# A change to a kernel

A Trainium2 kernel in Tile. Each change is traced through the code before it is run; then its result is given, and at the end why.

## The inputs

From the reference program:

~~~python
D_MODEL = 1024
BATCH = 1
SEQ = 512
DEPTH = 1
HEAD_DIM = 64
ATTN_HEADS = 8
DILATION_GROUPS = ((128, 1), (512, 4), (2048, 16))
N_GROUPS = len(DILATION_GROUPS)
ATTN_WIDTH = ATTN_HEADS * HEAD_DIM
QKV_WIDTH = N_GROUPS * ATTN_WIDTH
BLOCK = 128
ROPE_THETA = 10000.0
NEG_INF = -1e30
SSM_GROUP = 16
SSM_GROUPS = 32
SSM_WIDTH = SSM_GROUP * SSM_GROUPS
SSM_STATE = 64
DT_MIN = 1e-3
DT_MAX = 1e-1
N_BRANCH = 2
IN_WIDTH = 3 * QKV_WIDTH + SSM_WIDTH + N_BRANCH * D_MODEL
D_FF = -(-(8 * D_MODEL) // (3 * 256)) * 256
DN_ALPHA = (2.0 * DEPTH) ** 0.25
DN_BETA = (8.0 * DEPTH) ** -0.25
LN_EPS = 1e-5
kernel_name = "dilated_attn_s5_gated_hybrid_deepnorm"
~~~

The reference program's inputs, by name, type and shape:

~~~text
x: float32 [1, 512, 1024]
w_in: float32 [1, 1024, 7168]
b_gate: float32 [1, 2, 1024]
w_attn_br: float32 [1, 512, 1024]
w_ssm_br: float32 [1, 512, 1024]
w_out: float32 [1, 1024, 1024]
ssm_a_re: float32 [1, 32, 64]
ssm_a_im: float32 [1, 32, 64]
ssm_log_dt: float32 [1, 32]
ssm_b_re: float32 [1, 32, 64, 16]
ssm_b_im: float32 [1, 32, 64, 16]
ssm_c_re: float32 [1, 32, 16, 64]
ssm_c_im: float32 [1, 32, 16, 64]
ssm_d: float32 [1, 512]
w_glu: float32 [1, 512, 1024]
ln1_g: float32 [1, 1024]
ln1_b: float32 [1, 1024]
w_ff_gate: float32 [1, 1024, 2816]
w_ff_up: float32 [1, 1024, 2816]
w_ff_down: float32 [1, 2816, 1024]
ln2_g: float32 [1, 1024]
ln2_b: float32 [1, 1024]
~~~

## The kernel

This version passes the check below. Parts that the changes do not touch are left out, as marked.

~~~python
import math
from contextlib import ExitStack
import numpy as np
import concourse.bass as bass
import concourse.tile as tile
from concourse import mybir
F32 = mybir.dt.float32
F32R = mybir.dt.float32r
I32 = mybir.dt.int32
AF = mybir.ActivationFunctionType
ALU = mybir.AluOpType
P = 128
S = 512
D = 1024
KT = D // P
NTT = S // P
DFF = 2816
NFF = DFF // P
NH = 8
NPAIR = 4
NG = 32
NGP = 16
ALPHA = 2.0 ** 0.25
EPS = 1e-5
RND = 12582912.0
NEG = -1e30
AHEAD = 100
NLAST = 4
UNIT_U = 0
UNIT_QKV = 2
UNIT_GATE = 20
N_IN_UNITS = 28
def emit(ctx, tc, i, out, probe=None):
    nc = tc.nc
    pe, dve, act, pool, sp = nc.tensor, nc.vector, nc.scalar, nc.gpsimd, nc.sync
    cp = ctx.enter_context(tc.tile_pool(name="cp", bufs=1))
    wp = ctx.enter_context(tc.tile_pool(name="wp", bufs=2))
    ap_ = ctx.enter_context(tc.tile_pool(name="ap_", bufs=4))
    ps = ctx.enter_context(tc.tile_pool(name="ps", bufs=8, space=bass.MemoryType.PSUM))
    dr = ctx.enter_context(tc.tile_pool(name="dr", bufs=1, space=bass.MemoryType.DRAM))
    def bank(name):
        return ps.tile([P, 512], F32, tag="bank", name=name)
    def split(hi, lo, src, scale=None):
        if scale is None:
            act.copy(hi, src)
            dve.tensor_tensor(lo, src, hi.bitcast(F32), op=ALU.subtract)
        else:
            act.mul(hi, src, scale)
            dve.scalar_tensor_tensor(lo, src, scale, hi.bitcast(F32), op0=ALU.mult, op1=ALU.subtract)
    def weights(src, shape, name, slot=None):
        raw = wp.tile([P, 2048], F32, tag="wraw", name=f"{name}_raw")
        sp.dma_start(raw, src)
        k, c = shape
        res = []
        for u in range(2):
            if slot is None:
                hi = wp.tile([P, 1024], F32R, tag="whi", name=f"{name}_hi{u}", bufs=3)
                lo = wp.tile([P, 1024], F32R, tag="wlo", name=f"{name}_lo{u}", bufs=3)
            else:
                hl = slot(f"{name}_{u}", F32R)
                hi, lo = hl[:, 0:1024], hl[:, 1024:2048]
            with tc.high_priority(AHEAD):
                split(hi, lo, raw[:, 1024 * u : 1024 * (u + 1)])
            res.append((hi.rearrange("p (k c) -> p k c", k=k), lo.rearrange("p (k c) -> p k c", k=k)))
        return res
    def mm3(dst, a, b, first, last):
        pe.matmul(dst, a[0], b[0], start=first, stop=False)
        pe.matmul(dst, a[0], b[1], start=False, stop=False)
        pe.matmul(dst, a[1], b[0], start=False, stop=last)
    def act_pair(name):
        hi = [ap_.tile([P, 4, 512], F32R, tag="act", name=f"{name}_hi{j}") for j in range(2)]
        lo = [ap_.tile([P, 4, 512], F32R, tag="act", name=f"{name}_lo{j}") for j in range(2)]
        return hi, lo
    def kslice(pair, k, cols=slice(None)):
        return pair[0][k // 4][:, k % 4, cols], pair[1][k // 4][:, k % 4, cols]
    pa_ctx = ExitStack()
    pa = pa_ctx.enter_context(tc.tile_pool(name="pa", bufs=1))
    at = pa_ctx.enter_context(tc.tile_pool(name="at", bufs=2))
    def big(name, dt=F32):
        return pa.tile([P, 2048], dt, tag="big", name=name, bufs=9)
    def gat(name, dt=F32):
        return pa.tile([P, 2048], dt, tag="gat", name=name, bufs=4)
    warm = at.tile([P, 512], F32, tag="tv", name="warm")
    pool.memset(warm, 0.0)
    wb_ = bank("warm_b")
    for _ in range(5):
        pe.matmul(wb_, warm[:, 0:P], warm, start=True, stop=True)
    ident = cp.tile([P, P], F32, name="ident")
    xr = [wp.tile([P, 2048], F32, tag="wraw", name=f"x_raw{j}") for j in range(2)]
    xp = act_pair("x")
    small = pa.tile([P, 3, NGP], F32, name="small")
    act.dma_start(small, i["ssm_small"])
    wu0_raw = big("wu0_raw")
    for q in range(4):
        cs = slice(1024 * (q % 2), 1024 * (q % 2) + 1024)
        sp.dma_start(xr[q // 2][:, cs], i["xT"][:, 1024 * q : 1024 * q + 1024])
        if q < 2:
            act.dma_start(wu0_raw[:, cs], i["w_in"][UNIT_U][:, cs])
    wu0 = []
    for q in range(4):
        for e in range(2):
            k = 2 * q + e
            split(xp[0][k // 4][:, k % 4, :], xp[1][k // 4][:, k % 4, :], xr[q // 2][:, 512 * (k % 4) : 512 * (k % 4) + 512])
        if q < 2:
            hi = wp.tile([P, 1024], F32R, tag="whi", name=f"wu0_hi{q}", bufs=3)
            lo = wp.tile([P, 1024], F32R, tag="wlo", name=f"wu0_lo{q}", bufs=3)
            split(hi, lo, wu0_raw[:, 1024 * q : 1024 * (q + 1)])
            wu0.append(tuple(z.rearrange("p (k c) -> p k c", k=8) for z in (hi, lo)))
    rope = pa.tile([P, 2, 512], F32, name="rope")
    masks = pa.tile([P, 2, 256], F32, name="masks")
    bgate = pa.tile([P, 16], F32, name="bgate")
    prep = gat("prep")
    sm = prep[:, 0:1024].rearrange("p (a r e) -> p a r e", a=2, r=2)
    zt = prep[:, 1024:2048]
    dmat = pa.tile([P, 8, 16], F32, name="dmat")
    sp.dma_start(sm, i["ssm_bc"])
    sp.dma_start(dmat, i["dmat"])
    sp.dma_start(bgate, i["bgate"])
    sp.dma_start(ident, i["ident"])
    sp.dma_start(rope, i["rope"])
    sp.dma_start(masks, i["masks"])
    dve.tensor_scalar(bgate, bgate, 0.5, None, op0=ALU.mult)
    t16s = pa.tile([P, 12, NGP], F32, name="t16s")
    n16 = iter(range(12))
    def t16():
        return t16s[:, next(n16), :]
    def ts(o, a, s1, op0, s2=None, op1=None):
        if s2 is None:
            dve.tensor_scalar(o, a, s1, None, op0=op0)
        else:
            dve.tensor_scalar(o, a, s1, s2, op0=op0, op1=op1)
    def stt(o, a, s1, b, op0, op1):
        dve.scalar_tensor_tensor(o, a, s1, b, op0=op0, op1=op1)
    def tt(o, a, b, op):
        dve.tensor_tensor(o, a, b, op=op)
    def nearest(o, a, scale):
        ts(o, a, scale, ALU.mult)
        ts(o, o, RND, ALU.add)
        ts(o, o, RND, ALU.subtract)
    w0, w1, w2, w3, w4, w5 = (t16() for _ in range(6))
    wi = t16().bitcast(I32)
    def exp16(o, a):
        ts(w0, a, -160.0, ALU.max, 140.0, ALU.min)
# ... lines 144 to 190 left out
    are, aim, ldt = (small[:, j, :] for j in range(3))
    dtt, er, cr, ci, den = (t16() for _ in range(5))
    pw = pa.tile([P, 2, NGP, 9], F32, name="pw")
    pwr = pa.tile([P, 2, NGP, 8], F32, name="pwr")
    a8 = pa.tile([P, 2, NGP, 8], F32, name="a8")
# ... lines 196 to 219 left out
    tt(ci, ci, den, ALU.mult)
    def cmul(eng, dst_r, dst_i, ar, ai, br, bi, tmp, negi=False):
        eng.tensor_tensor(dst_r, ar, br, op=ALU.mult)
        eng.tensor_tensor(tmp, ai, bi, op=ALU.mult)
        eng.tensor_tensor(dst_r, dst_r, tmp, op=ALU.subtract)
        eng.tensor_tensor(dst_i, ar, bi, op=ALU.mult)
        eng.tensor_tensor(tmp, ai, br, op=ALU.mult)
        eng.tensor_tensor(dst_i, dst_i, tmp, op=ALU.add)
    def bc(a, n):
        return a.unsqueeze(2).broadcast_to([P, NGP, n])
    ptmp = pa.tile([P, NGP, 4], F32, name="ptmp")
    def powers(t, n0, base):
        s = slice(n0 + 1, 2 * n0 + 1)
        lim = min(t.shape[3], 2 * n0 + 1)
        s = slice(n0 + 1, lim)
        m = lim - n0 - 1
        cmul(dve, t[:, 0, :, s], t[:, 1, :, s], t[:, 0, :, 1 : m + 1], t[:, 1, :, 1 : m + 1],
             bc(t[:, 0, :, n0], m), bc(t[:, 1, :, n0], m), ptmp[:, :, :m])
    for n0 in (1, 2, 4):
        powers(pw, n0, None)
    dve.tensor_copy(a8[:, :, :, 1], pw[:, :, :, 8])
    for n0 in (1, 2, 4):
        powers(a8, n0, None)
    for j in range(8):
        dve.tensor_copy(pwr[:, :, :, j], pw[:, :, :, 8 - j])
    a64 = pa.tile([P, 2, NGP], F32, name="a64")
    cmul(dve, a64[:, 0], a64[:, 1], a8[:, 0, :, 7], a8[:, 1, :, 7], a8[:, 0, :, 1], a8[:, 1, :, 1], ptmp[:, :, 0])
    bb = pa.tile([P, 2, NGP, 16], F32, name="bb")
    btmp = zt[:, 0:256].rearrange("p (g h) -> p g h", g=NGP)
    b_raw = sm[:, 0].rearrange("p r (g h) -> p r g h", h=16)
    c_raw = sm[:, 1].rearrange("p r (g h) -> p r g h", h=16)
    cmul(pool, bb[:, 0], bb[:, 1], bc(cr, 16), bc(ci, 16), b_raw[:, 0], b_raw[:, 1], btmp)
    pwn = pa.tile([P, NGP, 8], F32, name="pwn")
    ts(pwn, pw[:, 1, :, 0:8], -1.0, ALU.mult)
    def outer(eng, dst, a, b, bn, gh, neg):
        nq = 1 if eng is pool else 2
        for q in range(nq):
            n = 8 // nq
            gs = slice(8 * gh + n * q, 8 * gh + n * (q + 1))
            ds = slice(n * q, n * (q + 1))
            sh = [P, n, 8, 16]
            if nq == 1:
                z = zt
            else:
                z = at.tile([P, 512], F32, tag="tv", name=f"z{gh}{q}{int(neg)}")
            z = z.rearrange("p (g j h) -> p g j h", g=n, j=8)
            ar, ai = (a[:, r, gs].unsqueeze(2).broadcast_to(sh) for r in range(2))
            br, bi = (b[:, r, gs, 0:8].unsqueeze(3).broadcast_to(sh) for r in range(2))
            dre, dim = dst[:, ds, 0], dst[:, ds, 1]
            eng.tensor_tensor(dre, ar, br, op=ALU.mult)
            eng.tensor_tensor(z, ai, bi, op=ALU.mult)
            eng.tensor_tensor(dre, dre, z, op=ALU.subtract)
            if neg:
                bm = bn[:, gs, 0:8].unsqueeze(3).broadcast_to(sh)
                eng.tensor_tensor(dim, ar, bm, op=ALU.mult)
            else:
                eng.tensor_tensor(dim, ar, bi, op=ALU.mult)
            eng.tensor_tensor(z, ai, br, op=ALU.mult)
            eng.tensor_tensor(dim, dim, z, op=ALU.subtract if neg else ALU.add)
    pmT = [None, None]
    zss = [None, None]
    ca = [None, None]
    def make_zs(gh):
        zss[gh] = gat(f"zs{gh}").rearrange("p (g r j h) -> p g r j h", g=8, r=2, j=8)
        outer((pool, dve)[gh], zss[gh], bb, pwr, None, gh, False)
    def make_ca(gh):
        t = gat(f"ca{gh}").rearrange("p (g r j h) -> p g r j h", g=8, r=2, j=8)
        outer((pool, dve)[gh], t, c_raw, pw, pwn, gh, True)
        ca[gh] = t.rearrange("p g r j h -> p g r (j h)")
    def make_pm(gh):
        pmT[gh] = big(f"pmT{gh}").rearrange("p (g r m) -> p g r m", g=8, r=2)
        zf = zss[gh].rearrange("p g r j h -> p (g r) (j h)")
        pf = pmT[gh].rearrange("p g r m -> p (g r m)")
        for q in range(4):
            b = bank(f"pt{gh}{q}")
            for e in range(4):
                pe.transpose(b[:, 128 * e : 128 * e + 128], zf[:, 4 * q + e, :], ident)
            act.copy(pf[:, 512 * q : 512 * (q + 1)], b)
    kdr = dr.tile([NG, 16, 240], F32, name="kdr")
    tm = [None, None]
    def make_k():
        zer = pa.tile([16, 1, 112], F32, name="zer")
        pool.memset(zer, 0.0)
        sp.dma_start(kdr.rearrange("g h e -> h g e")[:, :, 0:112], zer.broadcast_to([16, NG, 112]))
        ksb = big("ksb")[:, 0:1024].rearrange("p (a e) -> p a e", a=8)
        for q2 in range(2):
            b = bank(f"kb{q2}")
            for gq in range(4 * q2, 4 * q2 + 4):
                for q in range(4):
                    g = 4 * gq + q
                    gp, par = g // 2, g % 2
                    rows = slice(64 * par, 64 * par + 64)
                    for r in range(2):
                        pe.matmul(b[32 * q : 32 * q + 16, 128 * (gq % 4) : 128 * (gq % 4) + 128],
                                  bb[rows, r, gp, :], ca[gp // 8][rows, gp % 8, r, :],
                                  start=(r == 0), stop=(r == 1), tile_position=(64 * par, 32 * q))
            for q in range(4):
                rows = slice(32 * q, 32 * q + 16)
                act.copy(ksb[rows, 4 * q2 : 4 * q2 + 4, :], b[rows].rearrange("p (g e) -> p g e", g=4))
        for q in range(4):
            rows = slice(32 * q, 32 * q + 16)
            dve.tensor_tensor(ksb[rows, :, 0:16], ksb[rows, :, 0:16], dmat[rows], op=ALU.add)
            sp.dma_start(kdr.rearrange("(a q) h e -> q h a e", q=4)[q][:, :, 112:240], ksb[rows])
        for j in range(2):
            tm[j] = big(f"tm{j}").rearrange("p (g m) -> p g m", g=16)
        for j in range(8):
            for h in range(2):
                sp.dma_start(tm[h][16 * j : 16 * j + 16],
                             kdr.rearrange("g h e -> h g e")[:, 16 * h : 16 * h + 16, 16 * (7 - j) : 16 * (7 - j) + 128])
    def proj_unit(idx, name):
        return weights(i["w_in"][idx], (8, 128), name)
    def proj_tile(w, c, name):
        b = bank(name)
        for k in range(KT):
            mm3(b, (w[c][0][:, k, :], w[c][1][:, k, :]), kslice(xp, k), k == 0, k == KT - 1)
        return b
    udr = dr.tile([512, 512], F32, name="udr")
    ydr = dr.tile([512, 512], F32, name="ydr")
    ssm = {}
    def u_tile(w, un, c):
        if un == 0:
            if c == 1:
                return
            ssm["usb"] = big("usb").rearrange("p (q t) -> p q t", q=4)
            bs = [bank(f"pu0{e}") for e in range(2)]
            for kh in range(2):
                for e in range(2):
                    for k in range(4 * kh, 4 * kh + 4):
                        mm3(bs[e], (wu0[e][0][:, k, :], wu0[e][1][:, k, :]), kslice(xp, k), k == 0, k == KT - 1)
            for e in range(2):
                act.copy(ssm["usb"][:, e, :].rearrange("p (j c) -> p c j", j=8),
                         bs[e].rearrange("p (c j) -> p c j", j=8))
            return
        usb = ssm["usb"]
        b = proj_tile(w, c, f"pu{un}{c}")
        act.copy(usb[:, 2 * un + c, :].rearrange("p (j c) -> p c j", j=8),
                 b.rearrange("p (c j) -> p c j", j=8))
        if un == 1 and c == 1:
            sp.dma_start(udr.rearrange("(q p) t -> p q t", p=P), usb)
            ssm["ut"] = big("ut").rearrange("p (g c) -> p g c", g=NG)
            for j in range(8):
                sp.dma_start(ssm["ut"][16 * j : 16 * j + 16],
                             udr.rearrange("(g h) (j c) -> j h g c", h=16, j=8)[j])
    def state_inputs():
        ut = ssm["ut"]
        sst = big("sst").rearrange("p (r g c) -> p r g c", r=2, g=NGP)
        for r in range(2):
            for hf in range(2):
                b = bank(f"sb{r}{hf}")
                for gp in range(8 * hf, 8 * hf + 8):
                    for par in range(2):
                        pe.matmul(b[64 * par : 64 * par + 64, 64 * (gp % 8) : 64 * (gp % 8) + 64],
                                  pmT[hf][:, gp % 8, r, 64 * par : 64 * par + 64], ut[:, 2 * gp + par, :],
                                  start=True, stop=True)
                act.copy(sst[:, r, 8 * hf : 8 * hf + 8, :], b.rearrange("p (g c) -> p g c", g=8))
        sv = sst.rearrange("p r g (b s) -> p r g b s", s=8)
        c1, c2 = (zt[:, 256 * j : 256 * (j + 1)].rearrange("p (r g b) -> p r g b", r=2, g=NGP) for j in range(2))
        sh3 = [P, NGP, 8]
        m_r, m_i = (a8[:, r, :, 1].unsqueeze(2).broadcast_to(sh3) for r in range(2))
        for s in range(1, 8):
            lr, li = sv[:, 0, :, :, s - 1], sv[:, 1, :, :, s - 1]
            nr, ni = sv[:, 0, :, :, s], sv[:, 1, :, :, s]
            pool.tensor_tensor(c1[:, 0], lr, m_r, op=ALU.mult)
            pool.tensor_tensor(c1[:, 1], li, m_r, op=ALU.mult)
            pool.tensor_tensor(c2[:, 0], li, m_i, op=ALU.mult)
            pool.tensor_tensor(c2[:, 1], lr, m_i, op=ALU.mult)
            pool.tensor_tensor(nr, nr, c1[:, 0], op=ALU.add)
            pool.tensor_tensor(nr, nr, c2[:, 0], op=ALU.subtract)
            pool.tensor_tensor(ni, ni, c1[:, 1], op=ALU.add)
            pool.tensor_tensor(ni, ni, c2[:, 1], op=ALU.add)
        gx = pwr.rearrange("p r g j -> p r (g j)").rearrange("p r (b g) -> p r b g", g=NGP)
        pool.memset(gx[:, :, 0, :], 0.0)
        pool.tensor_copy(gx[:, :, 1, :], sv[:, :, :, 0, 7])
        e1 = pa.tile([P, 2, NGP], F32, name="e1")
        for b in range(1, 7):
            cmul(pool, gx[:, 0, b + 1], gx[:, 1, b + 1], gx[:, 0, b], gx[:, 1, b], a64[:, 0], a64[:, 1], e1[:, 0])
            pool.tensor_tensor(gx[:, :, b + 1, :], gx[:, :, b + 1, :], sv[:, :, :, b, 7], op=ALU.add)
        hst = gat("hst").rearrange("p (r g b s) -> p r g b s", r=2, g=NGP, b=8)
        hsh = [P, NGP, 8, 8]
        gr, gi = (gx[:, r].rearrange("p b g -> p g b").unsqueeze(3).broadcast_to(hsh) for r in range(2))
        qr, qi = (a8[:, r].unsqueeze(2).broadcast_to(hsh) for r in range(2))
        cmul(pool, hst[:, 0], hst[:, 1], gr, gi, qr, qi, zt.rearrange("p (g b s) -> p g b s", g=NGP, b=8))
        for r in range(2):
            pool.tensor_tensor(hst[:, r, :, :, 1:8], hst[:, r, :, :, 1:8], sv[:, r, :, :, 0:7], op=ALU.add)
        hf_ = hst.rearrange("p r g b s -> p r g (b s)")
        ssm["hf"] = hst.rearrange("p r g b s -> p r g (b s)")
    def ssm_out(q):
        if q == 0:
            ssm["ysb"] = big("ysb").rearrange("p (g c) -> p g c", g=NG)
        ysb, ut, hf_ = ssm["ysb"], ssm["ut"], ssm["hf"]
        b = bank(f"yb{q}")
        half, par = q // 2, q % 2
        rows = slice(64 * par, 64 * par + 64)
        for gl in range(8):
            g = 2 * (8 * half + gl) + par
            pe.matmul(b[:, 64 * gl : 64 * gl + 64], tm[g // 16][:, g % 16, :], ut[:, g, :],
                      start=(gl == 0), stop=False)
        for gl in range(8):
            gp = 8 * half + gl
            for r in range(2):
                pe.matmul(b[:, 64 * gl : 64 * gl + 64], ca[half][rows, gl, r, :], hf_[rows, r, gp, :],
                          start=False, stop=(r == 1 and gl == 7))
        y2 = at.tile([P, 512], F32, tag="sw", name=f"y2_{q}")
        act.square(y2, b)
        ts(y2, y2, 0.044715, ALU.mult, 1.0, ALU.add)
        tt(y2, y2, b, ALU.mult)
        act.activation(y2, y2, AF.Tanh, scale=math.sqrt(2.0 / math.pi))
        stt(ysb.rearrange("p (f g a) c -> p f a g c", f=2, a=2)[:, half, par],
            y2.rearrange("p (g c) -> p g c", g=8), 1.0, b.rearrange("p (g c) -> p g c", g=8), ALU.add, ALU.mult)
        if q == 3:
            yv = ydr.rearrange("(g h) (i c) -> i h g c", h=16, i=8)
            for j in range(8):
                sp.dma_start(yv[j], ysb[16 * j : 16 * j + 16])
            ssm["ych"] = big("ych")
            sp.dma_start(ssm["ych"].rearrange("p (q t) -> p q t", q=4), ydr.rearrange("(q p) t -> p q t", p=P))
    st = [pa.tile([P, 2, 4, NH], F32, name=f"st{j}") for j in range(2)]
    oa = [big(f"oa{j}").rearrange("p (q t) -> p q t", q=4) for j in range(2)]
    def qk_tile(dv, w, c, g, hp, name):
        b = proj_tile(w, c, f"p{name}{hp}")
        sw = at.tile([P, 512], F32, tag="sw", name=f"sw{name}{hp}")
        cq = at.tile([P, 512], F32, tag="cq", name=f"cq{name}{hp}")
        dve.stream_shuffle(sw, b, list(range(16, 32)) + list(range(16)))
        tt(cq, b, rope[:, 0, :], ALU.mult)
        (dve if g < 2 else pool).tensor_tensor(sw, sw, rope[:, 1, :], op=ALU.mult)
        if g == 0:
            tt(dv[:, hp, :], cq, sw, ALU.add)
        else:
            tt(dv[:, hp, :].rearrange("p (r n) -> p n r", r=4), cq.rearrange("p (n r) -> p n r", r=4),
               sw.rearrange("p (n r) -> p n r", r=4), ALU.add)
    def v_tile(dv, w, un, tt2, g, name):
        b = bank(f"p{name}{un}{tt2}")
        for th in range(2):
            tb = 2 * tt2 + th
            for k in range(KT):
                xh, xl = kslice(xp, k)
                if g == 0:
                    xh, xl = (z[:, 128 * tb : 128 * tb + 128] for z in (xh, xl))
                else:
                    xh, xl = (z.rearrange("p (n r) -> p r n", r=4)[:, tb, :] for z in (xh, xl))
                mm3(b[:, 256 * th : 256 * th + 256], (xh, xl),
                    (w[k // 4][0][:, k % 4, :], w[k // 4][1][:, k % 4, :]), k == 0, k == KT - 1)
        act.copy(dv[:, 2 * tt2 : 2 * tt2 + 2, 256 * un : 256 * un + 256], b.rearrange("p (b c) -> p b c", b=2))
    units = {}
    def attn_keys(kind, blk):
        if kind == 0:
            return [(qkv[0], kb) for kb in range(max(blk - 1, 0), blk + 1)]
        return [(qkv[1], blk), (qkv[2], blk)]
    def attn_scores(kind, h, b2):
        hp, hh = h // 2, h % 2
        rows = slice(64 * hh, 64 * hh + 64)
        sb = bank(f"s{kind}{h}{b2}")
        pts = []
# ... lines 472 to 489 left out
        for blk, ks, n, so, mk in pts:
            sx = at.tile([P, 256], F32, tag="sx", name=f"sx{kind}{h}{blk}")
            pt = at.tile([P, 256], F32, tag="pt", name=f"pt{kind}{h}{blk}")
# ... lines 493 to 497 left out
    def attn_turn(kind, h, b2):
# ... lines 499 to 504 left out
        tv = at.tile([P, 512], F32, tag="tv", name=f"tv{kind}{h}{b2}")
# ... lines 506 to 510 left out
        units[kind, h, b2] = pts, tv
    def attn_values(kind, h, b2):
        hp, hh = h // 2, h % 2
        pts, tv = units.pop((kind, h, b2))
# ... lines 515 to 526 left out
    def merge_stats():
        sel = at.tile([8, NPAIR, P], F32, tag="sw", name="sel")
# ... lines 529 to 531 left out
        for kind in range(2):
# ... lines 533 to 541 left out
        mg = at.tile([8, 512], F32, tag="sw", name="mg")
        zg = at.tile([8, 512], F32, tag="cq", name="zg")
        tt(mg, sts[0][0], sts[1][0], ALU.min)
        for kind in range(2):
# ... lines 546 to 550 left out
        selr = at.tile([8, NPAIR, P], F32R, tag="tv", name="selr")
# ... lines 552 to 554 left out
        for kind in range(2):
            tt(sts[kind][0], sts[kind][0], zg, ALU.mult)
            split(whl[kind][0], whl[kind][1], sts[kind][0])
        merged.update(sel=selr, w=whl)
        for n in ("h", "l"):
            merged[n] = big(f"at{n}", F32R).rearrange("p (q t) -> p q t", q=4)
    def merge_pair(hp):
        wb = [bank(f"wb{hp}{k}") for k in range(2)]
        for kind in range(2):
            for e in range(2):
                pe.matmul(wb[kind], merged["sel"][:, hp, :], merged["w"][kind][e], start=(e == 0), stop=(e == 1))
        tt(oa[0][:, hp, :], oa[0][:, hp, :], wb[0], ALU.mult)
        a1 = at.tile([P, 512], F32, tag="cq", name=f"a1{hp}")
        tt(a1.rearrange("p (n r) -> p n r", r=4), oa[1][:, hp, :].rearrange("p (r n) -> p n r", r=4),
           wb[1].rearrange("p (n r) -> p n r", r=4), ALU.mult)
        tt(a1, a1, oa[0][:, hp, :], ALU.add)
        split(merged["h"][:, hp, :], merged["l"][:, hp, :], a1)
    gts = [None] * 4
    def gate_tile(w, un, c):
        ch = 2 * un + c
        if ch % 4 == 0:
            gts[ch // 4] = gat(f"gt{ch // 4}").rearrange("p (q t) -> p q t", q=4)
        b = proj_tile(w, c, f"pg{ch}")
        act.activation(gts[ch // 4][:, ch % 4, :], b, AF.Tanh, bias=bgate[:, ch : ch + 1], scale=0.5)
    qkv = [None] * 3
    fill = {}
    def at_step(n, fn, *a):
        fill.setdefault(n, []).append((fn, a))
    steps = []
    for un in range(2):
        for c in range(2):
            steps.append(("u", un, c))
    for g in range(3):
        for which in ("k", "q", "v"):
            for un in range(2):
                for c in range(2):
                    steps.append((which, g, un, c))
    for un in range(8):
        for c in range(2):
            steps.append(("g", un, c))
    at_step(0, make_zs, 0)
    at_step(0, make_zs, 1)
    at_step(0, make_ca, 0)
    at_step(0, make_ca, 1)
    at_step(6, make_pm, 0)
    at_step(8, make_pm, 1)
    at_step(10, state_inputs)
    at_step(13, make_k)
    for q in range(4):
        at_step(21 + 2 * q, ssm_out, q)
    def weave(kind, order, first, num=1, den=1):
        n = len(order)
        for j in range(n + 2):
            sidx = first + j * num // den
            if 0 <= j - 2:
                at_step(sidx, attn_values, kind, *order[j - 2])
            if 0 <= j - 1 < n:
                at_step(sidx, attn_turn, kind, *order[j - 1])
            if j < n:
                at_step(sidx, attn_scores, kind, *order[j])
    order = [(2 * hp + hh, b2) for hp in range(NPAIR) for b2 in range(2) for hh in range(2)]
    weave(0, order, 17)
    weave(1, order, 39, 3, 4)
    gluin = {}
    def split_y():
        yh, yl = (big(f"y{n}", F32R) for n in ("h", "l"))
        split(yh, yl, ssm["ych"], 0.5)
        gluin["y"] = [z.rearrange("p (q t) -> p q t", q=4) for z in (yh, yl)]
    at_step(52, split_y)
    at_step(53, merge_stats)
    def weights_for(sidx):
        t = steps[sidx]
        if t[0] == "u":
            return proj_unit(UNIT_U + t[1], f"wu{t[1]}")
        if t[0] == "g":
            return proj_unit(UNIT_GATE + t[1], f"wg{t[1]}")
        which, g, un, _ = t
        idx = UNIT_QKV + 6 * g + 2 * "kqv".index(which) + un
        if which == "v":
            return weights(i["w_in"][idx], (4, 256), f"wv{g}{un}")
        return proj_unit(idx, f"w{which}{g}{un}")
    for n, t in enumerate(steps):
        if n % 2 == 0 and n > 0:
            w = weights_for(n)
        if t[0] == "u":
            u_tile(w if n > 1 else None, t[1], t[2])
        elif t[0] == "g":
            gate_tile(w, t[1], t[2])
        else:
            which, g, un, c = t
            if un == 0 and c == 0:
                dv = big(f"{which}{g}").rearrange("p (b c) -> p b c", b=4)
                if which == "k":
                    qkv[g] = [None, dv, None]
                else:
                    qkv[g][0 if which == "q" else 2] = dv
            if which == "v":
                v_tile(dv, w, un, c, g, f"v{g}")
            else:
                qk_tile(dv, w, c, g, 2 * un + c, f"{which}{g}")
        for fn, a in fill.get(n, ()):
            fn(*a)
    for n in sorted(m for m in fill if m >= len(steps)):
        for fn, a in fill[n]:
            fn(*a)
    gh_, gl_ = (big(f"g{n}", F32R).rearrange("p (q t) -> p q t", q=4) for n in ("h", "l"))
    for un in range(2):
        w = weights(i["w_glu"][un], (4, 256), f"wl{un}")
        for c in range(2):
            bs = []
            for e in range(2):
                b = bank(f"gl{un}{c}{e}")
                for k in range(4):
                    co = slice(128 * e, 128 * e + 128)
                    mm3(b, (w[c][0][:, k, co], w[c][1][:, k, co]), (gluin["y"][0][:, k, :], gluin["y"][1][:, k, :]), k == 0, k == 3)
                bs.append(b)
            th = at.tile([P, 512], F32, tag="sw", name=f"th{un}{c}")
            act.activation(th, bs[1], AF.Tanh, scale=0.5)
            stt(th, th, 1.0, bs[0], ALU.add, ALU.mult)
            split(gh_[:, 2 * un + c, :], gl_[:, 2 * un + c, :], th, 0.5)
            if un == 0:
                merge_pair(2 * c)
                merge_pair(2 * c + 1)
    mx = act_pair("mix")
    for un in range(2):
        wa = weights(i["w_abr"][un], (4, 256), f"wa{un}")
        ws = weights(i["w_sbr"][un], (4, 256), f"ws{un}")
        for c in range(4):
# ... lines 683 to 691 left out
            m2 = at.tile([P, 512], F32, tag="sw", name=f"m2{ch}")
            m1 = at.tile([P, 512], F32, tag="cq", name=f"m1{ch}")
# ... lines 694 to 700 left out
    pb = ctx.enter_context(tc.tile_pool(name="pb", bufs=1))
    bt = ctx.enter_context(tc.tile_pool(name="bt", bufs=2))
    def ffslot(name, dt=F32):
        return pb.tile([P, 2048], dt, tag="ff", name=name, bufs=11)
# ... lines 705 to 709 left out
    hn = pb.tile([P, NTT, D], F32, name="hn")
    epsb = pb.tile([P, 2], F32, name="epsb")
    pool.memset(epsb[:, 0:1], -0.5)
    def rstd(mv):
        ts(mv[:, 2:3], mv[:, 1:2], EPS, ALU.add)
        pool.tensor_tensor(mv[:, 3:4], mv[:, 2:3], epsb[:, 0:1], op=ALU.pow)
    def scaled(z, mv, g, b):
        stt(z, z, mv[:, 0:1], g, ALU.subtract, ALU.mult)
        stt(z, z, mv[:, 3:4], b, ALU.mult, ALU.add)
    bst1 = [bt.tile([P, 2, 6], F32, name=f"bsta{t}", bufs=1) for t in range(NTT)]
    hp_ = tuple([ffslot(f"h{n}{j}", F32R).rearrange("p (k t) -> p k t", k=4) for j in range(2)] for n in "hl")
    def wo_part(w, un, t):
        b = bank(f"wo{un}{t}")
        d = b[:, 0:256]
        for k in range(KT):
            mm3(d, kslice(mx, k, slice(128 * t, 128 * t + 128)),
                (w[k // 4][0][:, k % 4, :], w[k // 4][1][:, k % 4, :]), k == 0, k == KT - 1)
        cs = slice(256 * un, 256 * un + 256)
        stt(hn[:, t, cs], xn[t // 2][:, t % 2, cs], ALPHA, d, ALU.mult, ALU.add)
    def norm_h(t):
        mv = bt.tile([P, 4], F32, tag="mv", name=f"mva{t}")
        dve.bn_stats(bst1[t][:, 1, :], hn[:, t, 512:1024])
        dve.bn_aggr(mv[:, 0:2], bst1[t])
        rstd(mv)
        for j in range(2):
            cs = slice(512 * j, 512 * j + 512)
            scaled(hn[:, t, cs], mv, lnb[:, 0, cs], lnb[:, 1, cs])
    def turn_h(t):
        z = hn[:, t, :]
        tsl = slice(128 * t, 128 * t + 128)
        for j in range(2):
            b = bank(f"hb{t}{j}")
            for e in range(4):
                k = 4 * j + e
                pe.transpose(b[:, 128 * e : 128 * e + 128], z[:, 128 * k : 128 * k + 128], ident)
            split(hp_[0][j][:, :, tsl], hp_[1][j][:, :, tsl], b.rearrange("p (e c) -> p e c", e=4))
    for un in range(2):
# ... lines 747 to 753 left out
        for un in (2, 3):
# ... lines 755 to 761 left out
    def ff_weights(src, kk, name):
        raw = wp.tile([P, 2048], F32, tag="wraw", name=f"{name}_raw")
        sp.dma_start(raw, src)
        res = []
        for u in range(2):
            pl, nb = ((wp, 3), (pb, 2))[turn[0] % 5 >= 3]
            turn[0] += 1
            hi = pl.tile([P, 1024], F32R, tag="whi", name=f"{name}_hi{u}", bufs=nb)
            lo = pl.tile([P, 1024], F32R, tag="wlo", name=f"{name}_lo{u}", bufs=nb)
# ... lines 771 to 774 left out
    def ff_mm(f, e, cs):
        if (f, e) not in fb:
            fb[f, e] = bank(f"fg{f}{e}")
        for k in range(KT):
            mm3(fb[f, e][:, cs], (fw[f][e][0][:, k, :], fw[f][e][1][:, k, :]), kslice(hp_, k, cs), k == 0, k == KT - 1)
    def ff_gate(f):
        if f % 2 == 0:
# ... lines 782 to 784 left out
            else:
                slot = ap_.tile([P, 4, 512], F32R, tag="act", name=f"ff{f // 2}")
                ffs.append(slot.rearrange("p (e c) t -> p e c t", e=2))
        cur = ffs[-1]
        th = bt.tile([P, 512], F32, tag="fth", name=f"fth{f}")
        act.activation(th, fb[f, 0], AF.Tanh, scale=0.5)
# ... lines 791 to 793 left out
    first = [(0, 0), (0, 1), (1, 0), (1, 1)]
# ... lines 795 to 814 left out
    def down(w, k, t, e):
        f, c = k // 2, k % 2
        mm3(acc[t][e], (ffs[f][:, 0, c, 128 * t : 128 * t + 128], ffs[f][:, 1, c, 128 * t : 128 * t + 128]),
            (w[0][:, 0, 512 * e : 512 * e + 512], w[1][:, 0, 512 * e : 512 * e + 512]), k == 0, k == NFF - 1)
# ... lines 819 to 826 left out
    for t in range(NTT):
        z = hn[:, t, :]
        bst = bt.tile([P, 2, 6], F32, tag="bst", name=f"bstb{t}")
        mv = bt.tile([P, 4], F32, tag="mv", name=f"mvb{t}")
# ... lines 831 to 838 left out
        if t < NTT - 1:
            nm = bt.tile([P, 1], F32, tag="nm", name=f"nm{t}")
# ... lines 841 to 852 left out
    half = 32
# ... lines 854 to 863 left out
    prev, cur = j >= q, j <= q
# ... lines 865 to 868 left out
    for hp in range(NPAIR):
# ... lines 870 to 883 left out
    def units(m, nk, cols):
        k, c = m.shape
        t = m.reshape(k // (nk * P), nk, P, c // cols, cols).transpose(0, 3, 2, 1, 4)
        return np.ascontiguousarray(t.reshape(-1, P, nk * cols))
    def pairs(m, nk, cols):
        k, c = m.shape
        t = m.reshape(nk, P, c // (2 * cols), 2, cols).transpose(2, 1, 3, 0, 4)
        return t.reshape(-1, P, 2 * nk * cols)
# ... lines 892 to 894 left out
    def state(m):
        return m.reshape(NGP, 2, 64, *m.shape[2:]).transpose(1, 2, 0, *range(3, m.ndim + 1)).reshape(P, NGP, *m.shape[2:])
    are, aim = state(a["ssm_a_re"][0]), state(a["ssm_a_im"][0])
# ... lines 898 to 914 left out
def build(inputs, probe=None):
    import concourse.bacc as bacc
    a = {k: np.asarray(v) for k, v in inputs.items()}
    arrays = {f"in_{k}": np.ascontiguousarray(v) for k, v in {**layout(a), **constants()}.items()}
    nc = bacc.Bacc("TRN2", target_bir_lowering=False, num_devices=1)
    aps = {k[3:]: nc.dram_tensor(k, v.shape, mybir.dt.from_np(v.dtype), kind="ExternalInput").ap()
           for k, v in arrays.items()}
    out = nc.dram_tensor("out_dram", (S, D), F32, kind="ExternalOutput").ap()
    with tile.TileContext(nc) as tc:
        with ExitStack() as ctx:
            with tc.manual_schedule(engines={mybir.EngineType.PE}):
                emit(ctx, tc, aps, out, probe)
    return nc, arrays
def kernel(**inputs):
    from concourse.bass_utils import run_bass_kernel_spmd
    nc, arrays = build(inputs)
    r = run_bass_kernel_spmd(nc, [arrays], core_ids=[0])
    return np.asarray(r.results[0]["out_dram"]).reshape(1, S, D)
~~~

## The check

Each version is built for the chip and then run in the instruction-level simulator with its race detector on. The run must end, and the outputs must be finite and agree with the reference within bounds. A version can fail by a data race, a semaphore race, a deadlock, NaN or inf, wrong values, a read of memory that it has not written, or a refusal by the build. The simulator fills memory that was never written with NaN and refuses most reads of bytes that still belong to an earlier tile. Tile gives a tile its slot at its first write; tiles of one tag take their slots in the order in which the code first writes them, while other ready work may be reordered; a deadlock over slots is found when the kernel is built.

## Change 1, to the kernel above

~~~diff
--- before.py
+++ after.py
@@ -26,6 +26,7 @@
 NEG = -1e30
 AHEAD = 100
 NLAST = 4
+A0, A1 = 17.5, 39.5
 UNIT_U = 0
 UNIT_QKV = 2
 UNIT_GATE = 20
@@ -83,6 +84,8 @@
     warm = at.tile([P, 512], F32, tag="tv", name="warm")
     pool.memset(warm, 0.0)
     wb_ = bank("warm_b")
+    wact = at.tile([P, 1], F32, tag="wact", name="wact", bufs=1)
+    act.activation(wact, warm[:, 0:1], AF.Exp)
     for _ in range(5):
         pe.matmul(wb_, warm[:, 0:P], warm, start=True, stop=True)
     ident = cp.tile([P, P], F32, name="ident")
@@ -100,11 +103,13 @@
     for q in range(4):
         for e in range(2):
             k = 2 * q + e
-            split(xp[0][k // 4][:, k % 4, :], xp[1][k // 4][:, k % 4, :], xr[q // 2][:, 512 * (k % 4) : 512 * (k % 4) + 512])
+            with tc.high_priority():
+                split(xp[0][k // 4][:, k % 4, :], xp[1][k // 4][:, k % 4, :], xr[q // 2][:, 512 * (k % 4) : 512 * (k % 4) + 512])
         if q < 2:
             hi = wp.tile([P, 1024], F32R, tag="whi", name=f"wu0_hi{q}", bufs=3)
             lo = wp.tile([P, 1024], F32R, tag="wlo", name=f"wu0_lo{q}", bufs=3)
-            split(hi, lo, wu0_raw[:, 1024 * q : 1024 * (q + 1)])
+            with tc.high_priority():
+                split(hi, lo, wu0_raw[:, 1024 * q : 1024 * (q + 1)])
             wu0.append(tuple(z.rearrange("p (k c) -> p k c", k=8) for z in (hi, lo)))
     rope = pa.tile([P, 2, 512], F32, name="rope")
     masks = pa.tile([P, 2, 256], F32, name="masks")
@@ -120,8 +125,8 @@
     sp.dma_start(rope, i["rope"])
     sp.dma_start(masks, i["masks"])
     dve.tensor_scalar(bgate, bgate, 0.5, None, op0=ALU.mult)
-    t16s = pa.tile([P, 12, NGP], F32, name="t16s")
-    n16 = iter(range(12))
+    t16s = pa.tile([P, 14, NGP], F32, name="t16s")
+    n16 = iter(range(14))
     def t16():
         return t16s[:, next(n16), :]
     def ts(o, a, s1, op0, s2=None, op1=None):
@@ -244,6 +249,9 @@
         dve.tensor_copy(pwr[:, :, :, j], pw[:, :, :, 8 - j])
     a64 = pa.tile([P, 2, NGP], F32, name="a64")
     cmul(dve, a64[:, 0], a64[:, 1], a8[:, 0, :, 7], a8[:, 1, :, 7], a8[:, 0, :, 1], a8[:, 1, :, 1], ptmp[:, :, 0])
+    a8n, a64n = t16(), t16()
+    ts(a8n, a8[:, 1, :, 1], -1.0, ALU.mult)
+    ts(a64n, a64[:, 1], -1.0, ALU.mult)
     bb = pa.tile([P, 2, NGP, 16], F32, name="bb")
     btmp = zt[:, 0:256].rearrange("p (g h) -> p g h", g=NGP)
     b_raw = sm[:, 0].rearrange("p r (g h) -> p r g h", h=16)
@@ -282,10 +290,18 @@
     def make_zs(gh):
         zss[gh] = gat(f"zs{gh}").rearrange("p (g r j h) -> p g r j h", g=8, r=2, j=8)
         outer((pool, dve)[gh], zss[gh], bb, pwr, None, gh, False)
+    bb2 = prep[:, 0:512].rearrange("p (a g h) -> p a g h", a=2, h=16)
+    for r in range(2):
+        for par in range(2):
+            sp.dma_start(bb2[64 * r : 64 * r + 64, par], bb[64 * par : 64 * par + 64, r])
     def make_ca(gh):
         t = gat(f"ca{gh}").rearrange("p (g r j h) -> p g r j h", g=8, r=2, j=8)
         outer((pool, dve)[gh], t, c_raw, pw, pwn, gh, True)
-        ca[gh] = t.rearrange("p g r j h -> p g r (j h)")
+        ca[gh] = gat(f"cas{gh}").rearrange("p (a g e) -> p a g e", a=2, g=8)
+        tf = t.rearrange("p g r j h -> p r g (j h)")
+        for r in range(2):
+            for par in range(2):
+                sp.dma_start(ca[gh][64 * r : 64 * r + 64, par], tf[64 * par : 64 * par + 64, r])
     def make_pm(gh):
         pmT[gh] = big(f"pmT{gh}").rearrange("p (g r m) -> p g r m", g=8, r=2)
         zf = zss[gh].rearrange("p g r j h -> p (g r) (j h)")
@@ -308,11 +324,9 @@
                 for q in range(4):
                     g = 4 * gq + q
                     gp, par = g // 2, g % 2
-                    rows = slice(64 * par, 64 * par + 64)
-                    for r in range(2):
-                        pe.matmul(b[32 * q : 32 * q + 16, 128 * (gq % 4) : 128 * (gq % 4) + 128],
-                                  bb[rows, r, gp, :], ca[gp // 8][rows, gp % 8, r, :],
-                                  start=(r == 0), stop=(r == 1), tile_position=(64 * par, 32 * q))
+                    pe.matmul(b[32 * q : 32 * q + 16, 128 * (gq % 4) : 128 * (gq % 4) + 128],
+                              bb2[:, par, gp, :], ca[gp // 8][:, par, gp % 8, :],
+                              start=True, stop=True, tile_position=(0, 32 * q))
             for q in range(4):
                 rows = slice(32 * q, 32 * q + 16)
                 act.copy(ksb[rows, 4 * q2 : 4 * q2 + 4, :], b[rows].rearrange("p (g e) -> p g e", g=4))
@@ -328,9 +342,11 @@
                              kdr.rearrange("g h e -> h g e")[:, 16 * h : 16 * h + 16, 16 * (7 - j) : 16 * (7 - j) + 128])
     def proj_unit(idx, name):
         return weights(i["w_in"][idx], (8, 128), name)
-    def proj_tile(w, c, name):
+    def proj_tile(w, c, name, mid=None):
         b = bank(name)
         for k in range(KT):
+            if k == 4 and mid:
+                mid()
             mm3(b, (w[c][0][:, k, :], w[c][1][:, k, :]), kslice(xp, k), k == 0, k == KT - 1)
         return b
     udr = dr.tile([512, 512], F32, name="udr")
@@ -374,58 +390,58 @@
                 act.copy(sst[:, r, 8 * hf : 8 * hf + 8, :], b.rearrange("p (g c) -> p g c", g=8))
         sv = sst.rearrange("p r g (b s) -> p r g b s", s=8)
         c1, c2 = (zt[:, 256 * j : 256 * (j + 1)].rearrange("p (r g b) -> p r g b", r=2, g=NGP) for j in range(2))
-        sh3 = [P, NGP, 8]
-        m_r, m_i = (a8[:, r, :, 1].unsqueeze(2).broadcast_to(sh3) for r in range(2))
+        sh4 = [P, 2, NGP, 8]
+        m_r = a8[:, 0, :, 1].unsqueeze(1).unsqueeze(3).broadcast_to(sh4)
+        m_i, m_n = (z.unsqueeze(2).broadcast_to(sh4[:1] + sh4[2:]) for z in (a8[:, 1, :, 1], a8n))
         for s in range(1, 8):
-            lr, li = sv[:, 0, :, :, s - 1], sv[:, 1, :, :, s - 1]
-            nr, ni = sv[:, 0, :, :, s], sv[:, 1, :, :, s]
-            pool.tensor_tensor(c1[:, 0], lr, m_r, op=ALU.mult)
-            pool.tensor_tensor(c1[:, 1], li, m_r, op=ALU.mult)
-            pool.tensor_tensor(c2[:, 0], li, m_i, op=ALU.mult)
-            pool.tensor_tensor(c2[:, 1], lr, m_i, op=ALU.mult)
-            pool.tensor_tensor(nr, nr, c1[:, 0], op=ALU.add)
-            pool.tensor_tensor(nr, nr, c2[:, 0], op=ALU.subtract)
-            pool.tensor_tensor(ni, ni, c1[:, 1], op=ALU.add)
-            pool.tensor_tensor(ni, ni, c2[:, 1], op=ALU.add)
+            last, cur = sv[:, :, :, :, s - 1], sv[:, :, :, :, s]
+            pool.tensor_tensor(c1, last, m_r, op=ALU.mult)
+            pool.tensor_tensor(c2[:, 0], last[:, 1], m_n, op=ALU.mult)
+            pool.tensor_tensor(c2[:, 1], last[:, 0], m_i, op=ALU.mult)
+            pool.tensor_tensor(cur, cur, c1, op=ALU.add)
+            pool.tensor_tensor(cur, cur, c2, op=ALU.add)
         gx = pwr.rearrange("p r g j -> p r (g j)").rearrange("p r (b g) -> p r b g", g=NGP)
         pool.memset(gx[:, :, 0, :], 0.0)
         pool.tensor_copy(gx[:, :, 1, :], sv[:, :, :, 0, 7])
         e1 = pa.tile([P, 2, NGP], F32, name="e1")
+        e2 = pa.tile([P, 2, NGP], F32, name="e2")
+        q_r = a64[:, 0].unsqueeze(1).broadcast_to([P, 2, NGP])
         for b in range(1, 7):
-            cmul(pool, gx[:, 0, b + 1], gx[:, 1, b + 1], gx[:, 0, b], gx[:, 1, b], a64[:, 0], a64[:, 1], e1[:, 0])
-            pool.tensor_tensor(gx[:, :, b + 1, :], gx[:, :, b + 1, :], sv[:, :, :, b, 7], op=ALU.add)
+            pool.tensor_tensor(e1, gx[:, :, b], q_r, op=ALU.mult)
+            pool.tensor_tensor(e2[:, 0], gx[:, 1, b], a64n, op=ALU.mult)
+            pool.tensor_tensor(e2[:, 1], gx[:, 0, b], a64[:, 1], op=ALU.mult)
+            pool.tensor_tensor(e1, e1, e2, op=ALU.add)
+            pool.tensor_tensor(gx[:, :, b + 1, :], e1, sv[:, :, :, b, 7], op=ALU.add)
         hst = gat("hst").rearrange("p (r g b s) -> p r g b s", r=2, g=NGP, b=8)
         hsh = [P, NGP, 8, 8]
         gr, gi = (gx[:, r].rearrange("p b g -> p g b").unsqueeze(3).broadcast_to(hsh) for r in range(2))
         qr, qi = (a8[:, r].unsqueeze(2).broadcast_to(hsh) for r in range(2))
-        cmul(pool, hst[:, 0], hst[:, 1], gr, gi, qr, qi, zt.rearrange("p (g b s) -> p g b s", g=NGP, b=8))
+        cmul(dve, hst[:, 0], hst[:, 1], gr, gi, qr, qi, zt.rearrange("p (g b s) -> p g b s", g=NGP, b=8))
         for r in range(2):
-            pool.tensor_tensor(hst[:, r, :, :, 1:8], hst[:, r, :, :, 1:8], sv[:, r, :, :, 0:7], op=ALU.add)
-        hf_ = hst.rearrange("p r g b s -> p r g (b s)")
-        ssm["hf"] = hst.rearrange("p r g b s -> p r g (b s)")
+            dve.tensor_tensor(hst[:, r, :, :, 1:8], hst[:, r, :, :, 1:8], sv[:, r, :, :, 0:7], op=ALU.add)
+        h2 = big("h2").rearrange("p (a g c) -> p a g c", a=2, g=NGP)
+        hf = hst.rearrange("p r g b s -> p r g (b s)")
+        for r in range(2):
+            for par in range(2):
+                sp.dma_start(h2[64 * r : 64 * r + 64, par], hf[64 * par : 64 * par + 64, r])
+        ssm["h2"] = h2
     def ssm_out(q):
         if q == 0:
-            ssm["ysb"] = big("ysb").rearrange("p (g c) -> p g c", g=NG)
-        ysb, ut, hf_ = ssm["ysb"], ssm["ut"], ssm["hf"]
+            ssm["ysb"] = gat("ysb").rearrange("p (g c) -> p g c", g=NG)
+        ysb, ut, h2 = ssm["ysb"], ssm["ut"], ssm["h2"]
         b = bank(f"yb{q}")
-        half, par = q // 2, q % 2
-        rows = slice(64 * par, 64 * par + 64)
         for gl in range(8):
-            g = 2 * (8 * half + gl) + par
-            pe.matmul(b[:, 64 * gl : 64 * gl + 64], tm[g // 16][:, g % 16, :], ut[:, g, :],
-                      start=(gl == 0), stop=False)
-        for gl in range(8):
-            gp = 8 * half + gl
-            for r in range(2):
-                pe.matmul(b[:, 64 * gl : 64 * gl + 64], ca[half][rows, gl, r, :], hf_[rows, r, gp, :],
-                          start=False, stop=(r == 1 and gl == 7))
+            g = 8 * q + gl
+            gp, par = g // 2, g % 2
+            d = b[:, 64 * gl : 64 * gl + 64]
+            pe.matmul(d, tm[g // 16][:, g % 16, :], ut[:, g, :], start=True, stop=False)
+            pe.matmul(d, ca[gp // 8][:, par, gp % 8, :], h2[:, par, gp, :], start=False, stop=True)
         y2 = at.tile([P, 512], F32, tag="sw", name=f"y2_{q}")
         act.square(y2, b)
         ts(y2, y2, 0.044715, ALU.mult, 1.0, ALU.add)
         tt(y2, y2, b, ALU.mult)
         act.activation(y2, y2, AF.Tanh, scale=math.sqrt(2.0 / math.pi))
-        stt(ysb.rearrange("p (f g a) c -> p f a g c", f=2, a=2)[:, half, par],
-            y2.rearrange("p (g c) -> p g c", g=8), 1.0, b.rearrange("p (g c) -> p g c", g=8), ALU.add, ALU.mult)
+        stt(ysb[:, 8 * q : 8 * q + 8, :].rearrange("p g c -> p (g c)"), y2, 1.0, b, ALU.add, ALU.mult)
         if q == 3:
             yv = ydr.rearrange("(g h) (i c) -> i h g c", h=16, i=8)
             for j in range(8):
@@ -434,8 +450,8 @@
             sp.dma_start(ssm["ych"].rearrange("p (q t) -> p q t", q=4), ydr.rearrange("(q p) t -> p q t", p=P))
     st = [pa.tile([P, 2, 4, NH], F32, name=f"st{j}") for j in range(2)]
     oa = [big(f"oa{j}").rearrange("p (q t) -> p q t", q=4) for j in range(2)]
-    def qk_tile(dv, w, c, g, hp, name):
-        b = proj_tile(w, c, f"p{name}{hp}")
+    def qk_tile(dv, w, c, g, hp, name, mid):
+        b = proj_tile(w, c, f"p{name}{hp}", mid)
         sw = at.tile([P, 512], F32, tag="sw", name=f"sw{name}{hp}")
         cq = at.tile([P, 512], F32, tag="cq", name=f"cq{name}{hp}")
         dve.stream_shuffle(sw, b, list(range(16, 32)) + list(range(16)))
@@ -446,9 +462,11 @@
         else:
             tt(dv[:, hp, :].rearrange("p (r n) -> p n r", r=4), cq.rearrange("p (n r) -> p n r", r=4),
                sw.rearrange("p (n r) -> p n r", r=4), ALU.add)
-    def v_tile(dv, w, un, tt2, g, name):
+    def v_tile(dv, w, un, tt2, g, name, mid):
         b = bank(f"p{name}{un}{tt2}")
         for th in range(2):
+            if th == 1:
+                mid()
             tb = 2 * tt2 + th
             for k in range(KT):
                 xh, xl = kslice(xp, k)
@@ -570,11 +588,11 @@
         tt(a1, a1, oa[0][:, hp, :], ALU.add)
         split(merged["h"][:, hp, :], merged["l"][:, hp, :], a1)
     gts = [None] * 4
-    def gate_tile(w, un, c):
+    def gate_tile(w, un, c, mid):
         ch = 2 * un + c
         if ch % 4 == 0:
             gts[ch // 4] = gat(f"gt{ch // 4}").rearrange("p (q t) -> p q t", q=4)
-        b = proj_tile(w, c, f"pg{ch}")
+        b = proj_tile(w, c, f"pg{ch}", mid)
         act.activation(gts[ch // 4][:, ch % 4, :], b, AF.Tanh, bias=bgate[:, ch : ch + 1], scale=0.5)
     qkv = [None] * 3
     fill = {}
@@ -592,36 +610,38 @@
     for un in range(8):
         for c in range(2):
             steps.append(("g", un, c))
-    at_step(0, make_zs, 0)
-    at_step(0, make_zs, 1)
-    at_step(0, make_ca, 0)
-    at_step(0, make_ca, 1)
-    at_step(6, make_pm, 0)
-    at_step(8, make_pm, 1)
-    at_step(10, state_inputs)
-    at_step(13, make_k)
+    at_step(0.5, make_zs, 0)
+    at_step(0.5, make_zs, 1)
+    at_step(0.5, make_ca, 0)
+    at_step(0.5, make_ca, 1)
+    at_step(6.5, make_pm, 0)
+    at_step(8.5, make_pm, 1)
+    at_step(9.5, state_inputs)
+    at_step(13.5, make_k)
     for q in range(4):
-        at_step(21 + 2 * q, ssm_out, q)
-    def weave(kind, order, first, num=1, den=1):
-        n = len(order)
-        for j in range(n + 2):
-            sidx = first + j * num // den
-            if 0 <= j - 2:
-                at_step(sidx, attn_values, kind, *order[j - 2])
-            if 0 <= j - 1 < n:
-                at_step(sidx, attn_turn, kind, *order[j - 1])
-            if j < n:
-                at_step(sidx, attn_scores, kind, *order[j])
+        at_step(18 + 0.5 * q, ssm_out, q)
+    def weave(kind, order, first, pitch, lag):
+        for j, o in enumerate(order):
+            n = first + math.floor(2 * j * pitch) / 2
+            at_step(n + 2 * lag, attn_values, kind, *o)
+            at_step(n + lag, attn_turn, kind, *o)
+            at_step(n, attn_scores, kind, *o)
     order = [(2 * hp + hh, b2) for hp in range(NPAIR) for b2 in range(2) for hh in range(2)]
-    weave(0, order, 17)
-    weave(1, order, 39, 3, 4)
+    weave(0, order, A0, 1.0, 1.0)
+    weave(1, order, A1, 0.75, 1.0)
+    for n in fill:
+        rank = {attn_values: 0, attn_turn: 1, attn_scores: 2}
+        fill[n].sort(key=lambda z: rank.get(z[0], 3))
     gluin = {}
     def split_y():
         yh, yl = (big(f"y{n}", F32R) for n in ("h", "l"))
         split(yh, yl, ssm["ych"], 0.5)
         gluin["y"] = [z.rearrange("p (q t) -> p q t", q=4) for z in (yh, yl)]
-    at_step(52, split_y)
-    at_step(53, merge_stats)
+    at_step(52.5, split_y)
+    at_step(53.5, merge_stats)
+    def run_fill(n):
+        for fn, a in fill.pop(n, ()):
+            fn(*a)
     def weights_for(sidx):
         t = steps[sidx]
         if t[0] == "u":
@@ -636,10 +656,12 @@
     for n, t in enumerate(steps):
         if n % 2 == 0 and n > 0:
             w = weights_for(n)
+        def mid(n=n):
+            run_fill(n)
         if t[0] == "u":
             u_tile(w if n > 1 else None, t[1], t[2])
         elif t[0] == "g":
-            gate_tile(w, t[1], t[2])
+            gate_tile(w, t[1], t[2], mid)
         else:
             which, g, un, c = t
             if un == 0 and c == 0:
@@ -649,14 +671,12 @@
                 else:
                     qkv[g][0 if which == "q" else 2] = dv
             if which == "v":
-                v_tile(dv, w, un, c, g, f"v{g}")
+                v_tile(dv, w, un, c, g, f"v{g}", mid)
             else:
-                qk_tile(dv, w, c, g, 2 * un + c, f"{which}{g}")
-        for fn, a in fill.get(n, ()):
-            fn(*a)
-    for n in sorted(m for m in fill if m >= len(steps)):
-        for fn, a in fill[n]:
-            fn(*a)
+                qk_tile(dv, w, c, g, 2 * un + c, f"{which}{g}", mid)
+        run_fill(n + 0.5)
+    for n in sorted(fill):
+        run_fill(n)
     gh_, gl_ = (big(f"g{n}", F32R).rearrange("p (q t) -> p q t", q=4) for n in ("h", "l"))
     for un in range(2):
         w = weights(i["w_glu"][un], (4, 256), f"wl{un}")
~~~

### Trace

1. Hunks in order.
- `A0, A1 = 17.5, 39.5`: start positions for the weaves.
- `wact`: a [P,1] tile, own tag, bufs=1, written by an Exp of `warm`.
- `tc.high_priority()` around the x and wu0 splits.
- `t16s` goes from 12 to 14 columns; `a8n`, `a64n` are new.
- `bb2` is `prep[:, 0:512]`, filled by four DMAs.
- `make_ca` adds a second `gat` tile `cas{gh}`, filled by four DMAs.
- `make_k` uses one K=128 matmul at `tile_position=(0, 32 * q)`.
- `proj_tile`, `qk_tile`, `v_tile` and `gate_tile` gain `mid`.
- `state_inputs`: fused Pool scan, new `e2`, `hst` on DVE, `h2` in `big`.
- `ssm_out`: `ysb` moves to `gat`, g = 8q+gl, `start=True` per slice.
- The fill schedule gets half steps and a step-based lag.

2. `t16`: w0..w5 take 6, `wi` 1, dtt/er/cr/ci/den 5, which is 12; two more make 14. `iter(range(14))` covers them. `a8n` and `a64n` are written by `ts` right after `a64`'s `cmul`, before any Pool read in `state_inputs`.

3. Space, in bytes per partition while `pa` is open. cp 512. wp 16384+12288+12288=40960. ap_ 32768. big 73728. gat 32768. at: tv, sw, cq 4096 each, sx, pt 2048 each = 16384. Small pa tiles: small 192, rope 4096, masks 2048, bgate 64, dmat 512, t16s 896, pw 1152, pwr 1024, a8 1024, ptmp 256, a64 128, bb 2048, pwn 512, zer 448, e1 128, e2 128, st 512 = 15168. Sum 212288, plus `wact` padded to 32 = 212320. The Trainium skill gives about 208 KiB usable, about 212,800, leaving about 500. Growth is 288. Tiles in the omitted lines of attn_scores and merge_stats cannot be counted; nothing printed overflows. This remains a small build risk.

4. Does `bb2` destroy live data? `sm` is (a r e), so a=0 fills columns 0:512 as `b_raw` and a=1 fills 512:1024 as `c_raw`. `b_raw` is read only by `cmul(pool, bb...)`, which also produces the `bb` that the DMAs read. `c_raw` and `zt` lie outside 0:512. The dependency is on the same tile, so Tile orders the overwrite.

5. `make_k` algebra. `bb2` row 64r+n, index par, holds `bb[64par+n, r]`; the `cas` row 64r+n, index par, holds `tf[64par+n, r]`. Contracting 128 rows sums both r, including the negated imaginary part from `neg=True`. `cas` has 2·8·128=2048 columns and each DMA moves [64,8,128] on both sides. For g=9: gp=4, par=1, `ca[0][:, 1, 4, :]`. Output rows 32q..32q+15 match column tile 32q, and the operands start at partition 0. Each matmul is a complete group, so clearing bits loses nothing.

6. `gat` slots, bufs=4, first-write order: prep, zs0, zs1, t0, cas0, t1, cas1, hst, ysb, gt0. The first four fill the pool. Does cas0 wait for ever? zs0 is freed by `make_pm(0)` at 6.5, whose transposes need only zs0, `ident` and a bank. cas0 takes it, and its DMAs free t0. t1 takes that slot. cas1 takes zs1's slot after `make_pm(1)` at 8.5, and its DMAs free t1. hst takes that. Live: prep, cas0, cas1, hst. The h2 DMAs then free hst, and `make_k` frees prep, so ysb at 18 gets a slot. cas0 ends with `ssm_out(1)` at 18.5 and cas1 with `ssm_out(3)` at 19.5, well before gt0 at 40. Each release comes from PE work earlier in the manual order than the first PE consumer of the waiting tile. The chain closes.

7. `big` slots, bufs=9. At 9.5: ut, k0, pm0, q0, pm1, sst, h2 = 7. v0 at step 12 must be first written after h2. h2 waits on `hst`, which waits on matmuls of 9.5 and on the `gat` chain of 8.5; none depends on step 12 or later. At 13.5: ut, k0, q0, v0, h2, ksb, tm0, tm1 = 8, with sst gone after hst. With k1 and without ksb: 8 at 19.5. The sort puts `attn_values` before `ssm_out(3)`, but oa0 is first written only with the pair's last values, at 22.5, so ych is first and oa0 follows. ych needs a slot, and ut, h2, tm0 and tm1 are freed by the same `ssm_out(3)` matmuls that precede its DMA.

8. q2 at step 32 meets k0, q0, v0, k1, oa0, ych, q1, v1, k2 = 9. Its final add waits for k0 or q0, freed by scores at 17.5+15=32.5. PE reaches those scores because the projection bank is drained into `sw` and `cq`, two slots each, without needing q2. Tile 33 uses the second slots, after the scores. No cycle.

9. The scan. `m_r` is [P,1,16,1] broadcast to [P,2,16,8]; `last`, `cur`, `c1` have that shape. `c2[:, 0]` = li·(−mi), `c2[:, 1]` = lr·mi, so `cur` gains the complex product. s runs 1..7, reading s−1. For `gx`, b=1 makes b+1=2 and b=6 makes 7; `e1+e2` is the product, then `sv[..., b, 7]` is added. `e1`, `e2` are fully written before being read. Pool operands are all SBUF; Tile supplies the waits the skill's GPSIMD page requires. The DVE `hst` operands have at most three free dimensions and start at partition 0.

10. `ssm_out`. h2 rows carry r, matching `cas`. q=0: g 0..7; q=3: g 24..31, `tm[1][:, 8..15]`, gp 12..15. Do repeated `start=True` in one bank harm earlier slices? The Trainium skill (PSUM) says bits are cleared, not data, and each slice's second matmul has already landed in PE order before the next start. All 512 columns are written. Over the four q, `ysb` holds the same g at each index as with the old (f g a) view. `stt` reads only `b` from PSUM.

11. `mid`. A projection group stays open in its own bank at k==4 while the fill uses other banks, so no bits are shared. In `v_tile` the th=0 group is closed before `mid()`. Keys such as 18.0 equal the integer 18. Fills placed at integers fall on k, q, v or gate tiles, which all call it; the u steps have only 0.5.

12. Weave 1: n = 39.5, 40, 41, 41.5, 42.5, 43. Scores(1) at 40 precede turn(0) at 40.5. `pt` has two slots and one unit appears to use two. Is that a cycle? Scores(1) on PE writes only a bank; its `pt` writes wait for turn(0), which comes later on PE but needs only the older `pt` and a free bank. `tv`: turns at 40.5, 41, 42, 42.5, values at 41.5, 42, 43, 43.5, never more than two live; the sort runs values first. The bodies are partly left out, but the printed dependencies leave PE moving with 8 banks. The last values are at 52.5, before `split_y` (appended after the sort) and `merge_stats` at 53.5.

13. `wact` reads `warm` after the memset and has no reader; its slot is never contended. The priority wrappers change only order. `act` tiles have four slots for four tiles.

14. Forecast: every followed suspicion closed. The riskiest new access is the `cas0`/`cas1` slot chain, closed by `make_pm` at 6.5 and 8.5 preceding `state_inputs` and `make_k`. The remaining doubts are the margin of about 500 bytes and the overlapped kind-1 units in partly omitted code. A pass is expected.

Verdict before the run: it passes the check (chance of passing: 80 in 100).

### Result

The version passed the check.

## Why change 1 passed

A near version deadlocked:

~~~text
DeadlockException: Deadlock detected!
Tile ysb_1730 (needed by I-1753, InstTensorScalarPtr from kernel.py::138) is waiting for a slot of tag 'big' of pool 'pa' (bufs=9); all of that tag's slots are held by h2_990, k0_508, k1_1329, oa0_317, q0_678, q1_1525, tm1_1192, ut_489, v0_1036.
Tile y2_2_2096 (needed by I-2097, InstActivation from kernel.py::435) is waiting for a slot of tag 'sw' of pool 'at' (bufs=2); all of that tag's slots are held by y2_0_1748, y2_1_1918.
[cut]
~~~

From that version to this one (the hunks that bear on the fault; 4 others are left out):

~~~diff
--- before.py
+++ after.py
@@ -423,5 +428,5 @@
     def ssm_out(q):
         if q == 0:
-            ssm["ysb"] = big("ysb").rearrange("p (g c) -> p g c", g=NG)
+            ssm["ysb"] = gat("ysb").rearrange("p (g c) -> p g c", g=NG)
         ysb, ut, h2 = ssm["ysb"], ssm["ut"], ssm["h2"]
         b = bank(f"yb{q}")
@@ -612,8 +617,8 @@
     at_step(6.5, make_pm, 0)
     at_step(8.5, make_pm, 1)
-    at_step(10.5, state_inputs)
+    at_step(9.5, state_inputs)
     at_step(13.5, make_k)
     for q in range(4):
-        at_step(23 + 2 * q, ssm_out, q)
+        at_step(18 + 0.5 * q, ssm_out, q)
     def weave(kind, order, first, pitch, lag):
         for j, o in enumerate(order):
~~~

A tight place is the nine-slot tag `big` around the SSM output. At 19.5 it holds at most `ut, k0, q0, v0, h2, tm0, tm1, k1`, eight tiles (tm0 has its last reader in output 1, at 18.5); `ych` and then `q1` (step 20) need two more. Two lines keep it right: `ssm["ysb"] = gat("ysb")` takes ysb out of that tag, and `at_step(18 + 0.5 * q, ssm_out, q)` puts all four outputs before `q1`. Their matmuls are the last readers of tm0, tm1, ut and h2, and only two `y2` tiles need be live, because ysb can be written at once.

The near version had `big("ysb")` and `23 + 2 * q`. `q1` and then oa0 are first written before ysb, and oa0 needed a tenth slot. The presence of oa0 and tm0's absence among the holders show that oa0 likely took tm0's slot, freed once outputs 0 and 1 had read it. `ysb_1730` then found all nine held. y2_0 and y2_1 are read by the `stt` that writes ysb, so `y2_2_2096` found no `sw` slot. tm1, ut and h2 wait for outputs 2 and 3; the message is cut before the closing edge, so that part is likely.

The original kernel also kept ysb in `big`, but its state stayed in `gat` as `hst`; without h2, one of the nine slots was still free for ysb, first written at step 21. The deciding rule, slots given at first write in code order, comes from the check's text; the message gives the waiting tiles and the holders.

On a chip. No chip run of this version is shown, and a pass in the simulator leaves that open.

The trace in hindsight. The forecast was right. Steps 6 and 7 decided it: step 6 finds ysb a `gat` slot at 18, and step 7 counts eight `big` tiles at 19.5 and has the `ssm_out` matmuls free slots. One detail of step 7 is false: it has tm0 freed by the `ssm_out(3)` matmuls, but tm0 holds groups 0 to 15, so its last reader is `ssm_out(1)` at 18.5; only ut, h2 and tm1 wait for `ssm_out(3)`. The slot comes free earlier than the trace says, so the conclusion stands. The space sum recounts to 212320 with about 500 left. Step 7 does not mention `q1` at step 20, one of the holders in the near run. Step 12 rests partly on left-out attention bodies, with the guess that one unit "appears to use two" `pt` tiles; step 3 left omitted tiles uncounted. The pass settles both doubts for this build.

To carry over. When a change adds a long-lived tile to a full tag, as h2 is here, list the holders at each later first write in code order, and check that the last readers of some holder can run without the waiting tile or the small temporaries that its writer reads.
